# A change to a kernel

A Trainium2 kernel in Tile. Each change is traced through the code before it is run; then its result is given, and at the end why.

## The inputs

From the reference program:

~~~python
D_MODEL = 1024
BATCH = 1
SEQ = 256
DEPTH = 2
D_MIX = D_MODEL
CONV_W = D_MIX // 4
CONV_K = 31
POOL_W = D_MIX // 4
POOL_WINDOWS = (2, 4, 8, 16)
POOL_G = 4
POOL_GW = POOL_W // POOL_G
HEAD_DIM = 64
ATTN_W = D_MIX // 2
N_HEADS = ATTN_W // HEAD_DIM
IDX_HEADS = 4
IDX_DIM = 64
TOPK_MAX = 256
Q_BLOCK = 128
ROPE_THETA = 10000.0
PLE_DIM = 256
EPS = 1e-6
SPLITS = (CONV_W, CONV_W, CONV_W,
          POOL_W, POOL_W,
          ATTN_W, ATTN_W, ATTN_W, ATTN_W,
          IDX_HEADS * IDX_DIM, IDX_DIM, IDX_HEADS)
D_IN = 3 * CONV_W + 2 * POOL_W + 4 * ATTN_W + IDX_HEADS * IDX_DIM + IDX_DIM + IDX_HEADS
CTX_LEN = 256
GRID_W = 64
NEG_INF = -1e30
GLA_HEADS = 6
GLA_DK = 32
GLA_DV = 64
GLA_LOWRANK = 16
GLA_TAU = 16.0
GLA_CHUNK = 16
ROPE_BASE = 10000.0
SC_WIDTH = 256
SC_GROUPS = 4
NA_HEADS = 6
NA_DH = 64
NA_WIN_ROWS = 8
NA_WIN_COLS = 16
FFN_DIM = 2816
GLA_QK = GLA_HEADS * GLA_DK
GLA_V = GLA_HEADS * GLA_DV
NA_W = NA_HEADS * NA_DH
_drawn_inputs = setup_inputs
def setup_inputs(seed=0):
    out = dict(first_inputs(seed))
    for name, value in second_inputs(seed + 1).items():
        if name != "x":
            out[name + "_2"] = value
    return out
def setup_inputs(seed=0):
    import zlib
    import numpy as np
    out = dict(_drawn_inputs(seed))
    spreads = {}
    factors = {'conv_dw_b': 4.73,
     'conv_ln_b': 8.0,
     'conv_pw_b': 5.814,
     'pool_b': 6.271,
     'gla_wg2_fw_2': 2.916,
     'gla_bg_fw_2': 8.0,
     'gla_wg2_bw_2': 2.872,
     'gla_bg_bw_2': 8.0,
     'gla_norm_g_2': 6.386,
     'sc_conv_b_2': 8.0,
     'na_rpb_2': 64.0,
     'ffn_conv_b_2': 7.119,
     'norm_ffn_g_2': 2.962}
    for name, (base, spread) in spreads.items():
        noise = np.random.default_rng([zlib.crc32(name.encode()), seed]).standard_normal(out[name].shape)
        drawn = base * np.exp(spread * noise) if base else spread * noise
        out[name] = __import__('jax').numpy.asarray(drawn.astype(out[name].dtype))
    for name, factor in factors.items():
        out[name] = (out[name] * factor).astype(out[name].dtype)
    return out
~~~

## The kernel

This version passes the check below. Parts that the changes do not touch are left out, as marked.

~~~python
from contextlib import ExitStack
import numpy as np
import concourse.bass as bass
import concourse.tile as tile
from concourse import mybir
F32 = mybir.dt.float32
F32R = mybir.dt.float32r
U32 = mybir.dt.uint32
AF = mybir.ActivationFunctionType
ALU = mybir.AluOpType
AX = mybir.AxisListType
PSUM = bass.MemoryType.PSUM
D = 1024
T = 256
KT = 8
DEPTH = 2
# ... lines 17 to 22 left out
GC = 32
# ... lines 24 to 37 left out
    for k0 in range(0, k, per):
# ... lines 39 to 77 left out
def block1_small(i, a):
    parts = [
# ... lines 80 to 109 left out
        tt, t = np.arange(128)[:, None], np.arange(128)[None, :]
# ... lines 111 to 144 left out
    for half, js in enumerate(up_order()):
# ... lines 146 to 150 left out
def block2_small(i, a):
    cw = a["ffn_conv_w_2"][i]
    parts = [
# ... lines 154 to 186 left out
def consts2():
# ... lines 188 to 197 left out
    for back in range(2):
        m = np.zeros((128, 128 + 2 * nch))
        for i in range(128):
            c0 = i // c * c
# ... lines 202 to 214 left out
    same = j // c == i // c
# ... lines 216 to 222 left out
def layout(a):
    a = {k: np.asarray(v) for k, v in a.items()}
    d = {}
    units = []
# ... lines 227 to 232 left out
    d["units1"] = np.stack(units)
    d["sp1"] = np.stack(sp1)
    d["sw1"] = np.stack([block1_small_w(i, a) for i in range(DEPTH)])
    d["tokb"] = np.stack(tokb)
    d["xT"] = fm(a["x"][0].T, rng(0, T))
    d["pT"] = np.stack([fm(a["p"][i, 0].T, rng(0, T)) for i in range(DEPTH)])
    d["units2"] = np.stack([u for i in range(DEPTH) for u in block2_units(i, a)])
    d["sp2"] = np.stack([block2_small(i, a) for i in range(DEPTH)])
    d["wg2"] = np.stack([gate_weights(i, a) for i in range(DEPTH)])
    d["nab"] = np.stack([na_bias(i, a) for i in range(DEPTH)])
    d["wada"] = a["w_ada_2"].reshape(DEPTH, 8, 128, 6144)
# ... lines 244 to 246 left out
    d["c0"] = consts0()
    d["c1"] = consts1()
    return {k: np.ascontiguousarray(v) for k, v in d.items()}
class Prog:
    def __init__(s, ctx, tc, A, out, dbg=None):
        s.tc, s.nc, s.A, s.out = tc, tc.nc, A, out
        s.dbg = dbg or {}
        s.ctx = ctx
        s.const = ctx.enter_context(tc.tile_pool(name="const", bufs=1))
        s.wp = ctx.enter_context(tc.tile_pool(name="wp", bufs=1))
# ... lines 257 to 263 left out
    def t(s, shape, tag, bufs=1, dt=F32, pool=None):
        return (pool or s.tmp).tile(list(shape), dt, name=s.nm(tag), tag=tag, bufs=bufs)
    def bank(s, tag="ax", bufs=None):
        tag = s.banks.get(tag, tag)
        if not isinstance(tag, str):
            tag, bufs = tag
        return s.ps.tile([128, 512], F32, name=s.nm(tag), tag=tag, bufs=bufs)
    def mm(s, out, lhsT, rhs, start=True, stop=True, **kw):
        s.nc.tensor.matmul(out, lhsT, rhs, start=start, stop=stop, **kw)
    def mm3(s, out, l, r, start, stop):
        s.nc.tensor.matmul(out, l[0], r[0], start=start, stop=False)
        s.nc.tensor.matmul(out, l[0], r[1], start=False, stop=False)
        s.nc.tensor.matmul(out, l[1], r[0], start=False, stop=stop)
    def stt(s, out, a, sc, b, op0, op1):
        s.nc.vector.scalar_tensor_tensor(out, a, sc, b, op0, op1)
    def ts(s, out, a, s1, op0, s2=None, op1=None):
        if s2 is None:
# ... lines 281 to 285 left out
    def a(s, out, in_, func, bias=0.0, scale=1.0, accum=None):
        if accum is None:
            s.nc.scalar.activation(out, in_, func, bias=bias, scale=scale)
        else:
            s.nc.scalar.activation(out, in_, func, bias=bias, scale=scale, accum_out=accum)
    def split(s, hi, lo, src):
        s.nc.scalar.activation(hi, src, AF.Copy)
        s.nc.vector.tensor_sub(lo, src, hi.bitcast(F32))
# ... lines 294 to 298 left out
    def unit(s):
        u, nc = s.u, s.nc
        s.u += 1
        raw = s.wp.tile([128, 1024], F32, name=s.nm("raw"), tag="raw", bufs=4)
        nc.sync.dma_start(raw, s.dram[u])
        hl = s.wp.tile([128, 2, 1024], F32R, name=s.nm("hl"), tag="hl", bufs=s.nhl)
        s.split(hl[:, 0], hl[:, 1], raw)
        return hl
    def add(s, gen, front=False):
# ... lines 308 to 311 left out
    def tick(s, budget=1500.0):
        next(s.fill, None)
        while budget > 0 and s.tasks:
            for g in list(s.tasks):
                try:
                    c = next(g)
                except StopIteration:
                    s.tasks.remove(g)
                    break
                if c is not None:
                    budget -= c
                    break
            else:
                return
    def until(s, d, key):
        while key not in d:
            s.tick(1.0)
    def flush(s):
        while s.tasks:
            next(s.fill, None)
            moved = False
            for g in list(s.tasks):
                try:
                    if next(g) is not None:
# ... lines 336 to 342 left out
    def rstd_cols(s, sums, n, scale, tag="rs", out=None):
        nc = s.nc
        ms = s.t([128, n], tag + "m", 2)
        s.ts(ms, sums, scale, ALU.mult, EPS, ALU.add)
        r = s.t([128, n], tag + "r", 2) if out is None else out
        nc.gpsimd.tensor_tensor(r, ms, s.mhalf[:, :n], ALU.pow)
        return r
    def spread(s, r, n):
        ps = s.bank()
        dg = s.t([128, n, 128], "sq", 2)
        for i in range(n):
            s.ts(dg[:, i], s.ident, r[:, i : i + 1], ALU.mult)
            s.mm(ps[:, i * 128 : i * 128 + 128], s.ones, dg[:, i])
        return ps
# ... lines 357 to 363 stand in the diff
        s.tt(st["acc"], st["acc"], sq, ALU.add)
        if last:
# ... lines 366 to 383 stand in the diff
            nc.sync.dma_start(s.h[:, k : k + 2], xT[:, k : k + 2])
        c0 = s.const.tile([128, 256], F32, name="c0", tag="c0")
        nc.scalar.dma_start(c0, A["c0"])
# ... lines 387 to 393 stand in the diff
        nc.scalar.dma_start(s.x2[:, :, :T], A["ctxT"].rearrange("p (k t) -> p k t", k=KT))
        cc = s.const.tile([128, KT, 2], F32, name="cc", tag="cc")
        nc.scalar.dma_start(cc, A["cc"].rearrange("p (k j) -> p k j", k=KT))
        s.cs = s.const.tile([128, KT, 32], F32, name="cs", tag="cs")
        nc.gpsimd.memset(s.cs, 0.0)
        th = s.const.tile([128, KT, 2], F32, name="cth", tag="cth")
        s.a(th, cc, AF.Tanh, scale=0.5)
        s.ts(cc, cc, 0.5, ALU.mult)
        s.stt(s.cs[:, :, 0:2], th, 1.0, cc, ALU.add, ALU.mult)
        for i in range(DEPTH):
            sp = s.const.tile([128, A["sp2"].shape[2]], F32, name=s.nm("sp2"), tag=f"sp2{i}")
            nc.scalar.dma_start(sp, A["sp2"][i])
            s.sp2.append({n: sp[:, o : o + w] for n, (o, w) in SP2.items()})
    def ada(s, i):
        nc, A = s.nc, s.A
# ... lines 409 to 412 left out
        mod = s.const.tile([128, 48, 2], F32, name=s.nm("mod"), tag=f"mod{i}")
        s.mod.append(mod)
        bias = s.sp2[i]["ada"]
        for rd in range(6):
            ps = s.bank("ada", 1)
            for k in range(KT):
                w = s.t([128, 1024], "wada", 2)
                nc.sync.dma_start(w, A["wada"][i, k, :, rd * 1024 : rd * 1024 + 1024])
                for j in range(4):
                    s.mm(ps[j * 32 : j * 32 + 32, 0:256], s.cs[:, k], w[:, j * 256 : j * 256 + 256],
                         k == 0, k == KT - 1)
                yield 0
            e = s.t([128, 256], "adae", 1)
            s.a(e, ps[:, :256], AF.Copy)
            p2 = s.bank()
            for b in range(2):
                nc.tensor.transpose(p2[:, b * 128 : b * 128 + 128], e[:, b * 128 : b * 128 + 128], s.ident)
            for b in range(2):
                m = slice(rd * 8 + b, rd * 8 + 8, 2)
                s.tt(mod[:, m], p2[:, b * 128 : b * 128 + 128].rearrange("p (j s) -> p j s", s=32)[:, :, 0:2],
                     bias[:, m].unsqueeze(2).to_broadcast([128, 4, 2]), ALU.add)
            yield 0
    def block1(s):
        nc, A = s.nc, s.A
        with ExitStack() as c:
            s.tmp = c.enter_context(s.tc.tile_pool(name="b1", bufs=1))
            s.ps = c.enter_context(s.tc.tile_pool(name="ps1", bufs=1, space=PSUM))
            s.banks = {"mm": ("ax", 7), "ax": ("ax", 7), "ada": ("ada", 1)}
            c1 = s.t([128, 512 + 256 + 12 * 128], "c1")
            s.late = lambda: nc.scalar.dma_start(c1, A["c1"])
            s.cos, s.sin, s.tri = c1[:, 0:256], c1[:, 256:512], c1[:, 512:768]
            s.band = c1[:, 768:].rearrange("p (g j t) -> p g j t", g=4, j=3)
            for i in range(DEPTH):
                s.fill = s.ada(i)
                s.layer1(i)
                for _ in s.fill:
                    pass
            R = s.spread(s.rstd_cols(s.st["ps"][:, 0:2], 2, 1.0 / D), 2)
            s.st = {}
# ... lines 452 to 462 stand in the diff
        s.nc.vector.stream_shuffle(f(sh[:, :n]), f(raw), SHUF)
        cb = s.cos.unsqueeze(1).to_broadcast([128, n, T])
        sb = s.sin.unsqueeze(1).to_broadcast([128, n, T])
        s.tt(raw, raw, cb, ALU.mult)
        s.tt(sh[:, :n], sh[:, :n], sb, ALU.mult)
        s.tt(raw, raw, sh[:, :n], ALU.add)
    def layer1(s, i):
        nc, A = s.nc, s.A
        sp = s.t([128, A["sp1"].shape[2]], "sp1", 2)
        nc.scalar.dma_start(sp, A["sp1"][i])
        P = {n: sp[:, o : o + w] for n, (o, w) in SP1.items()}
        s.P = P
        sw = s.t([128, 640], "sw1", 1)
        nc.scalar.dma_start(sw, A["sw1"][i])
        P["pw"], P["plw"] = sw[:, 0:512], sw[:, 512:640]
        H = {}
        for n in ("b", "lng", "lnb"):
            H[n] = s.t([128, SP1[n][1]], "half" + n, 1)
            s.ts(H[n], P[n], 0.5, ALU.mult)
        tokb = s.t([128, 772], "tokb", 1)
        nc.scalar.dma_start(tokb, A["tokb"][i : i + 1, :].to_broadcast([128, 772]))
        pT = s.t([128, 2, T], "pT", 1)
        nc.scalar.dma_start(pT, A["pT"][i].rearrange("p (k t) -> p k t", k=2))
        pH = s.t([128, 2, T], "pH", 1, F32R)
        pL = s.t([128, 2, T], "pL", 1, F32R)
        h = s.h
        if i == 0:
            s.st = {}
# ... lines 491 to 502 stand in the diff
            j = bi[0]
            bi[0] += 1
            return P["b"][:, j : j + 1], H["b"][:, j : j + 1]
        val = s.t([128, 2, T], "val", 1)
# ... lines 507 to 526 stand in the diff
        us = [s.unit() for _ in range(3)]
        for tt in range(2):
            ps = s.bank("mm", 3)
# ... lines 530 to 540 stand in the diff
        s.add(s.index1(qi, ki, pin, st8), front=True)
        s.add(s.pool1(P, pin, cat, st8))
        qk = []
# ... lines 544 to 550 stand in the diff
            qk.append(raw)
        v = s.t([128, 2, 512], "v", 1)
        pss = [s.bank("mm", 3) for _ in range(2)]
        for uu in range(4):
            hl = s.unit()
            for tt in range(2):
# ... lines 557 to 570 stand in the diff
            s.a(th, ps[:, :T], AF.Tanh, bias=hb, scale=0.5)
            s.a(zh, ps[:, :T], AF.Identity, bias=hb, scale=0.5)
            s.stt(sil[:, j], th, 1.0, zh, ALU.add, ALU.mult)
            if j == 1:
                st8["p"] = sil[:, 0:2]
            if j == 3:
                st8["c"] = sil[:, 2:4]
            if j == 7:
                st8["a"] = sil[:, 4:8]
            s.tick()
# ... lines 581 to 591 stand in the diff
        s.stt(pL, pT, 0.5, pH.bitcast(F32), ALU.mult, ALU.subtract)
        h2 = s.h
# ... lines 594 to 608 stand in the diff
    def conv1(s, i, P, H, u, cat, st8):
        nc = s.nc
        acc = s.t([128, 2, T], "acc", 1)
        for j in range(2):
            s.ts(acc[:, j], u[:, j, 0:T], P["dw"][:, j * CONV_K : j * CONV_K + 1], ALU.mult,
                 P["dwb"][:, j : j + 1], ALU.add)
        for k in range(1, CONV_K):
            for j in range(2):
                c = j * CONV_K + k
                s.stt(acc[:, j], u[:, j, k : k + T], P["dw"][:, c : c + 1], acc[:, j], ALU.mult, ALU.add)
            yield 680
        o256 = s.t([128, 128], "o256", 1)
        s.ts(o256, s.ones, 1.0 / 256, ALU.mult)
        ps = s.bank()
        for j in range(2):
            s.mm(ps[:, :T], o256, acc[:, j], j == 0, j == 1)
        for j in range(2):
            s.tt(acc[:, j], acc[:, j], ps[:, :T], ALU.subtract)
        yield 700
        sq = s.t([128, 2, T], "csq", 1)
        s.a(sq, acc, AF.Square)
        st = s.bank()
        for tt in range(2):
            for j in range(2):
                s.mm(st[:, tt : tt + 1], sq[:, j, tt * 128 : tt * 128 + 128], s.ones[:, 0:1], j == 0, j == 1)
        R = s.spread(s.rstd_cols(st[:, 0:2], 2, 1.0 / 256, "cl"), 2)
        yield 400
        for j in range(2):
            s.tt(acc[:, j], acc[:, j], R[:, :T], ALU.mult)
            th = s.t([128, T], "th", 2)
            s.a(th, acc[:, j], AF.Tanh, bias=H["lnb"][:, j : j + 1], scale=H["lng"][:, j : j + 1])
            s.a(sq[:, j], acc[:, j], AF.Identity, bias=H["lnb"][:, j : j + 1], scale=H["lng"][:, j : j + 1])
            s.stt(sq[:, j], th, 1.0, sq[:, j], ALU.add, ALU.mult)
# ... lines 642 to 644 left out
        pw = P["pw"].rearrange("p (k f) -> p k f", k=2)
        for m in range(2):
            ps = s.bank()
            for j in range(2):
                s.mm(ps[:, :T], pw[:, j, m * 128 : m * 128 + 128], sq[:, j], j == 0, j == 1)
            s.stt(acc[:, m], ps[:, :T], P["pwb"][:, m : m + 1], st8["c"][:, m], ALU.add, ALU.mult)
            s.split(cat[0][:, m], cat[1][:, m], acc[:, m])
            yield 700
    def pool1(s, P, pin, cat, st8):
        for gp in range(2):
            ps = s.bank()
            for gh in range(2):
# ... lines 657 to 659 left out
                s.mm(o[:, 0:128], w[0], s.band[:, g, 0])
                s.mm(o[:, 128:256], w[1], s.band[:, g, 1], True, False)
                s.mm(o[:, 128:256], w[0], s.band[:, g, 2], False, True)
            d = s.t([128, T], "pd", 2)
            s.a(d, ps[:, :T], AF.Copy)
            p2 = [s.bank(), s.bank()]
            y = s.t([128, T], "py", 2)
            for gh in range(2):
                r = slice(gh * 64, gh * 64 + 64)
                s.mm(p2[gh][r, :T], P["plw"][r, gp * 64 : gp * 64 + 64], d[r])
            for gh in range(2):
                r = slice(gh * 64, gh * 64 + 64)
                s.ts(y[r], p2[gh][r, :T], P["plb"][r, gp : gp + 1], ALU.add, P["pls"][r, gp : gp + 1], ALU.mult)
# ... lines 673 to 676 left out
            s.split(cat[0][:, 2 + gp], cat[1][:, 2 + gp], y)
            yield 700
    def index1(s, qi, ki, pin, st8):
        nc = s.nc
        masks = []
        for qt in range(2):
            nk = 128 * (qt + 1)
            qs = slice(qt * 128, qt * 128 + 128)
            sc = s.t([128, T], "isc", 2)
            for hd in range(4):
                r = slice((hd % 2) * 64, (hd % 2) * 64 + 64)
                ps = s.bank()
                s.mm(ps[:, :nk], qi[r, hd // 2, qs], ki[r, 0, :nk])
                rl = s.t([128, T], "irl", 2)
                s.a(rl[:, :nk], ps[:, :nk], AF.Relu, scale=0.125)
                s.stt(sc[:, :nk], rl[:, :nk], pin[:, qt, 256 + hd : 257 + hd],
                      s.tri[:, T - nk :] if hd == 0 else sc[:, :nk], ALU.mult, ALU.add)
# ... lines 694 to 696 left out
            for it in range(TOPK // 8):
                src = sc if it == 0 else wk
                nc.vector.max(m8, src[:, :nk])
                nc.vector.match_replace(wk[:, :nk], m8, src[:, :nk], LOWEST)
                yield 600
            mk = s.t([128, nk], f"imk{qt}", 1)
            s.tt(mk, wk[:, :nk], sc[:, :nk], ALU.not_equal)
# ... lines 704 to 707 left out
    def attn1(s, q, k, v, cat, st8):
# ... lines 709 to 711 left out
        for pr in range(4):
            po = None
            for qt in range(2):
                nk = 128 * (qt + 1)
                qs = slice(qt * 128, qt * 128 + 128)
                S = [s.bank(), s.bank()]
                mx = s.t([128, 2], "amx", 4)
                sm = s.t([128, 2], "asm", 4)
                L = s.t([128, 2, T], "aL", 2)
                for j in range(2):
                    r = slice(j * 64, j * 64 + 64)
                    s.mm(S[j][:, :nk], q[r, pr, qs], k[r, pr, :nk])
                for j in range(2):
                    nc.vector.tensor_tensor_reduce(
                        out=L[:, j, :nk], in0=S[j][:, :nk], in1=st8["m"][qt], scale=0.125, scalar=LOWEST,
                        op0=ALU.add, op1=ALU.max, accum_out=mx[:, j : j + 1])
                s.ts(mx, mx, -1.0, ALU.mult)
                yield 800
                for j in range(2):
                    s.a(L[:, j, :nk], L[:, j, :nk], AF.Exp, bias=mx[:, j : j + 1], accum=sm[:, j : j + 1])
                nc.vector.reciprocal(sm, sm)
                pt = s.bank()
                for j in range(2):
                    s.ts(L[:, j, :nk], L[:, j, :nk], sm[:, j : j + 1], ALU.mult)
# ... lines 736 to 740 left out
                s.a(PT[:, :w], pt[:, :w], AF.Copy)
                if po is None:
                    po = s.bank()
                for j in range(2):
                    hd = pr * 2 + j
                    for kt in range(qt + 1):
                        o = (j * (qt + 1) + kt) * 128
                        s.mm(po[j * 64 : j * 64 + 64, qs], v[:, kt, hd * 64 : hd * 64 + 64], PT[:, o : o + 128],
# ... lines 749 to 754 left out
            s.split(cat[0][:, 4 + pr], cat[1][:, 4 + pr], yc)
            yield 700
    def block2(s):
        nc, A = s.nc, s.A
        with ExitStack() as c:
            s.tmp = c.enter_context(s.tc.tile_pool(name="b2", bufs=1))
            s.ps = c.enter_context(s.tc.tile_pool(name="ps2", bufs=1, space=PSUM))
            s.banks = {"mm": ("mm", 3), "ax": ("ax", 5)}
            c2 = s.t([128, A["c2"].shape[1]], "c2")
            nc.scalar.dma_start(c2, A["c2"])
# ... lines 765 to 767 left out
            s.gm = [c2[:, 512 + i * w : 512 + (i + 1) * w] for i in range(2)]
            o = 512 + 2 * w
            s.gmask = c2[:, o : o + 640].bitcast(U32)
            s.sgn, s.qsc = c2[:, o + 640 : o + 641], c2[:, o + 641 : o + 642]
            s.AT = [s.t([128, 384], f"AT{r}") for r in range(4)]
            for r in range(4):
                nc.gpsimd.memset(s.AT[r], 0.0)
            for i in range(DEPTH):
                s.layer2(i)
            R = s.spread(s.rstd_cols(s.st["ps"][:, 0:2], 2, 1.0 / D), 2)
            for k in range(KT):
# ... lines 779 to 888 stand in the diff
            for u in range(4):
                for t in tp:
# ... lines 891 to 901 stand in the diff
        v = s.big([128, 4, 384])
        glr = s.t([128, 4, 32], "glr", 1, pool=s.mx)
# ... lines 904 to 914 stand in the diff
            s.tt(o[:, T:], o[:, T:], s.cos, ALU.mult)
            s.tt(sh, sh, s.sin, ALU.mult)
            s.tt(o[:, T:], o[:, T:], sh, ALU.add)
            qk[name] = o
            s.tick(2500)
        gw = s.t([33, 384], "wg2", 1, pool=s.mx)
        nc.scalar.dma_start(gw, A["wg2"][i])
        s.add(s.gla(i, P, gw, v, glr, qk, both, c0, st8))
        roped("kA", 0, 128, 1.0)
        roped("B", 0, 128, s.qsc)
        roped("qA", c0, 128, 32.0**-0.5)
        sc = s.t([128, 2, 512], "sco", 1, pool=s.mx)
        ns = n // T
# ... lines 928 to 937 stand in the diff
            vw = lambda ap: ap.rearrange("p (s t) -> p s t", t=T)
            s.tt(pp[:, :ns, 1 : 1 + T], vw(ps[:, :n]), vw(cg[:, :n]), ALU.mult)
            y = s.sl()
            yv = vw(y[:, :n])
            s.a(yv, pp[:, :ns, 1 : 1 + T], AF.Identity, bias=P["scb"][:, j : j + 1], scale=P["scw"][:, 2 + j : 3 + j])
# ... lines 943 to 956 stand in the diff
            s.stt(rs[:, j, c0:], th[:, :n], 1.0, rs[:, j, c0:], ALU.add, ALU.mult)
            s.tick(3000)
        st8["r"] = rs
        nq, nk = [], []
# ... lines 961 to 972 stand in the diff
            s.tick(3500)
# ... lines 974 to 984 stand in the diff
        nch = 128 // GC
        NC = 4 * nch
        tts = [0, 1, 2, 3] if both else [2, 3]
        gt = s.sl()
        nc.gpsimd.memset(gt[32:33], 1.0)
        ps = s.bank()
        for t in range(4):
            nc.tensor.transpose(ps[0:32, t * 128 : t * 128 + 128], glr[:, t], s.ident)
        s.a(gt[0:32], ps[0:32], AF.Copy)
        g, e = s.big([128, 4, 384]), s.big([128, 4, 384])
        for t in range(4):
            ps = s.bank()
            s.mm(ps[:, :384], gt[0:33, t * 128 : t * 128 + 128], gw)
# ... lines 998 to 1000 left out
        s.a(e, e, AF.Exp, scale=-1.0)
        s.a(e, e, AF.Ln, bias=1.0)
        s.tt(g, g, e, ALU.subtract)
# ... lines 1004 to 1011 left out
        for a, (d, off, dup) in enumerate([(0, 0, False), (1, 192, False), (0, 128, True), (1, 320, True)]):
            H = s.t([128, 4, 2 * nch], "gH", 2, pool=mx)
            for tp in ((0, 2) if d == 0 else (0, 2)):
                ps = s.bank()
                for t in (tp, tp + 1):
                    o = slice((t - tp) * w, (t - tp + 1) * w)
                    if dup:
                        for q in range(2):
                            s.mm(ps[q * 64 : q * 64 + 64, o], g[:, t, off : off + 64], s.gm[d])
                    else:
                        s.mm(ps[:, o], g[:, t, off : off + 128], s.gm[d])
                pv = ps[:, : 2 * w].rearrange("p (t w) -> p t w", t=2)
                nc.vector.tensor_copy(H[:, tp : tp + 2], pv[:, :, 128:])
                c = slice(tp * 128, tp * 128 + 256)
                vw = lambda ap: ap.rearrange("p (t w) -> p t w", t=2)
                needq = both or tp == 2
                if not dup:
                    if needq:
                        xq = s.t([128, T], "gx", 2, pool=mx)
                        s.a(vw(xq), pv[:, :, 0:128], AF.Exp)
                        s.tt(Q[a][:, c], qA[:, c], xq, ALU.mult)
                    xk = s.t([128, T], "gx", 2, pool=mx)
                    s.a(vw(xk), pv[:, :, 0:128], AF.Exp, scale=-1.0)
                    s.tt(K[a][:, c], kA[:, c], xk, ALU.mult)
                else:
                    x = s.t([128, T], "gx", 2, pool=mx)
                    s.a(vw(x), pv[:, :, 0:128], AF.Exp, scale=s.sgn)
                    o = slice(d * 64, d * 64 + 64)
# ... lines 1040 to 1044 left out
            D_ = s.t([128, NC], f"gD{a}", 1, pool=mx)
# ... lines 1046 to 1059 left out
        for t in range(4):
            ps = s.bank()
            for a in range(3):
                nc.tensor.transpose(ps[:, a * 128 : a * 128 + 128], K[a][:, t * 128 : t * 128 + 128], s.ident)
            s.a(kt[:, t], ps[:, :384], AF.Copy)
            yield 0
        U = s.t([128, 3, NC, 64], "gU", 1, pool=mx)
        fw = list(range(NC))
        bw = list(range(NC // 2))[::-1] + list(range(NC // 2, NC))[::-1]
        sel = [(0, 0, slice(0, 128)), (2, 0, slice(0, 64)), (1, 1, slice(0, 128)), (2, 1, slice(64, 128))]
        for pos in range(4):
            tb = (1, 0, 3, 2)[pos]
            bk = [s.bank() for _ in range(nch)]
            for c in range(nch):
                rows = slice(c * GC, c * GC + GC)
                for a, d, pr in sel:
                    t = tb if d else pos
                    for hq in range(pr.start // 32, pr.stop // 32):
                        hd = hq if a < 2 else 4 + hq % 2
                        s.mm(bk[c][hq * 32 : hq * 32 + 32, a * 64 : a * 64 + 64],
                             kt[rows, t, a * 128 + hq * 32 : a * 128 + hq * 32 + 32],
                             v[rows, t, hd * 64 : hd * 64 + 64])
            for st in range(nch):
                gs = pos * nch + st
                if gs == NC - 1:
                    break
                for a, d, pr in sel:
                    od = bw if d else fw
                    cur, nx = od[gs], od[gs + 1]
                    kv = bk[cur % nch][pr, a * 64 : a * 64 + 64]
                    if gs == 0:
                        nc.vector.tensor_copy(U[pr, a, nx], kv)
                    else:
                        Da = Dp[a] if a < 2 else Dp[2 + d]
                        s.stt(U[pr, a, nx], U[pr, a, cur], Da[pr, cur : cur + 1], kv, ALU.mult, ALU.add)
# ... lines 1095 to 1099 left out
        for t in tts:
            tc = slice(t * 128, t * 128 + 128)
            for r in range(4):
                ps = s.bank()
                rows = slice(r * 32, r * 32 + 32)
                units = (1, 0, 2) if r < 2 else (0, 1, 2)
                for o, a in enumerate(units):
                    s.mm(ps[:, o * 128 : o * 128 + 128], K[a][rows, tc], Q[a][rows, tc])
                m0 = 256 if r < 2 else 0
# ... lines 1109 to 1123 left out
            with s.tc.manual_schedule(engines={mybir.EngineType.PE}):
                for r in range(4):
                    ps = s.bank()
                    rows = slice(r * 32, r * 32 + 32)
# ... lines 1128 to 1159 left out
    def na(s, i, nq, nk, nv, both, st8):
        nc, A = s.nc, s.A
        mx = s.mx
        out = s.big([128, 3, 512])
        for pr in range(3):
            while len(nq) <= pr or "gla" not in st8:
                yield None
            bias = []
# ... lines 1168 to 1171 left out
            for lat in ((True, False) if both else (True,)):
# ... lines 1173 to 1176 left out
                for qt in range(2):
# ... lines 1178 to 1183 left out
                    sm = s.t([128, 2, 2], "nsm", 2, pool=mx)
# ... lines 1185 to 1203 left out
                    rc = s.t([128, 2], "nrc", 2, pool=mx)
# ... lines 1205 to 1227 left out
def program(ctx, tc, A, out, dbg=None):
# ... lines 1229 to 1250 left out
~~~

## The check

Each version is built for the chip and then run in the instruction-level simulator with its race detector on. The run must end, and the outputs must be finite and agree with the reference within bounds. A version can fail by a data race, a semaphore race, a deadlock, NaN or inf, wrong values, a read of memory that it has not written, or a refusal by the build. The simulator fills memory that was never written with NaN and refuses most reads of bytes that still belong to an earlier tile. Tile gives a tile its slot at its first write; tiles of one tag take their slots in the order in which the code first writes them, while other ready work may be reordered; a deadlock over slots is found when the kernel is built.

## Change 1, to the kernel above

~~~diff
--- before.py
+++ after.py
@@ -357,7 +357,7 @@
     def sumsq_add(s, st, src, n, first, last):
         sq = s.t([128, n * 128], "sq", 2)
         if first:
-            st["acc"] = s.t([128, n * 128], "sqa", 1)
+            st["acc"] = s.t([128, n * 128], "sqa", 2)
             s.a(st["acc"], src, AF.Square)
             return
         s.a(sq, src, AF.Square)
@@ -366,18 +366,22 @@
             st["ps"] = s.bank()
             for i in range(n):
                 s.mm(st["ps"][:, i : i + 1], st["acc"][:, i * 128 : i * 128 + 128], s.ones[:, 0:1])
-    def mtile(s, X, n=T, c0=0, nk=KT, unit=None, off=0, bank=None, ks=None):
+    def mv(s, e, k, c0, n):
+        if n == 2 * T:
+            return s.xx[:, :, e, k, :]
+        return s.xx[:, c0 // T, e, k, c0 % T : c0 % T + n]
+    def mtile(s, c0, n, unit=None, ks=range(KT)):
         hl = unit if unit is not None else s.unit()
-        ps = bank if bank is not None else s.bank("mm", 3)
-        ks = list(ks or range(nk))
+        ps = s.bank("mm", 3)
+        ks = list(ks)
         for k in ks:
-            w = (hl[:, 0, off + k * 128 : off + k * 128 + 128], hl[:, 1, off + k * 128 : off + k * 128 + 128])
-            s.mm3(ps[:, :n], w, (X[0][:, k, c0 : c0 + n], X[1][:, k, c0 : c0 + n]),
-                  k == ks[0], k == ks[-1])
+            w = [hl[:, e, k * 128 : k * 128 + 128] for e in range(2)]
+            s.mm3(ps[:, :n], w, [s.mv(e, k, c0, n) for e in range(2)], k == ks[0], k == ks[-1])
         return ps
     def setup(s):
         nc, A = s.nc, s.A
         s.x2 = s.const.tile([128, KT, 2 * T], F32, name="x2", tag="x2")
+        s.xx = s.const.tile([128, 2, 2, KT, T], F32R, name="xx", tag="xx")
         s.h = s.x2[:, :, T:]
         xT = A["xT"].rearrange("p (k t) -> p k t", k=KT)
         for k in range(0, KT, 2):
@@ -387,7 +391,6 @@
         s.ident, s.ones = c0[:, 0:128], c0[:, 128:256]
         s.mhalf = s.const.tile([128, 32], F32, name="mhalf", tag="mhalf")
         nc.gpsimd.memset(s.mhalf, -0.5)
-        s.sm = s.ctx.enter_context(s.tc.tile_pool(name="sm", bufs=1))
         s.sp2, s.mod = [], []
     def setup2(s):
         nc, A = s.nc, s.A
@@ -452,11 +455,6 @@
             for k in range(KT):
                 s.stt(s.h[:, k], s.h[:, k], s.P["fin"][:, k : k + 1], R[:, :T], ALU.mult, ALU.mult)
                 s.sumsq_add(s.st, s.h[:, k], 2, k == 0, k == KT - 1)
-            st = {}
-            for k in range(KT):
-                s.sumsq_add(st, s.x2[:, k, :T], 2, k == 0, k == KT - 1)
-            s.rctx = s.sm.tile([128, 2], F32, name="rctx", tag="rctx")
-            s.rstd_cols(st["ps"][:, 0:2], 2, 1.0 / D, out=s.rctx)
     def rope(s, raw, n):
         sh = s.t([128, 4, T], "ropes", 1)
         f = lambda x: x.rearrange("p a t -> p (a t)")
@@ -491,12 +489,11 @@
             for k in range(KT):
                 s.sumsq_add(s.st, h[:, k], 2, k == 0, k == KT - 1)
         R = s.spread(s.rstd_cols(s.st["ps"][:, 0:2], 2, 1.0 / D), 2)
-        X = [s.t([128, KT, T], f"n{j}", 1, F32R) for j in range(2)]
         for k in range(KT):
             n = s.t([128, T], "nf", 2)
             s.stt(n, h[:, k], P["g"][:, k : k + 1], R[:, :T], ALU.mult, ALU.mult)
-            s.split(X[0][:, k], X[1][:, k], n)
-        cat = [s.t([128, KT, T], f"cat{j}", 1, F32R) for j in range(2)]
+            s.split(s.xx[:, 1, 0, k], s.xx[:, 1, 1, k], n)
+        cat = [s.xx[:, 0, e] for e in range(2)]
         st8 = {}
         bi = [0]
         def bias():
@@ -507,20 +504,20 @@
         u = s.t([128, 2, T + CONV_K - 1], "u", 1)
         nc.gpsimd.memset(u[:, :, 0 : CONV_K - 1], 0.0)
         for j in range(2):
-            ps = s.mtile(X)
+            ps = s.mtile(T, T)
             s.a(val[:, j], ps[:, :T], AF.Identity, bias=bias()[1], scale=0.5)
             if i == 0 and j == 0:
                 s.late()
             s.tick()
         for j in range(2):
-            ps = s.mtile(X)
+            ps = s.mtile(T, T)
             th = s.t([128, T], "th", 2)
             s.a(th, ps[:, :T], AF.Tanh, bias=bias()[1], scale=0.5)
             s.stt(u[:, j, CONV_K - 1 :], th, 1.0, val[:, j], ALU.add, ALU.mult)
             s.tick()
         s.add(s.conv1(i, P, H, u, cat, st8))
         ki = s.t([128, 1, T], "ki", 1)
-        ps = s.mtile(X)
+        ps = s.mtile(T, T)
         s.a(ki[:, 0], ps[:, :T], AF.Identity, bias=bias()[0])
         s.rope(ki, 1)
         pin = s.t([128, 2, 260], "pin", 1)
@@ -530,11 +527,11 @@
             for k in range(KT):
                 o = (k % 3) * 260
                 w = [us[k // 3][:, j, o : o + 260] for j in range(2)]
-                s.mm3(ps[:, :260], [x[:, k, tt * 128 : tt * 128 + 128] for x in X], w, k == 0, k == KT - 1)
+                s.mm3(ps[:, :260], [s.mv(e, k, T + tt * 128, 128) for e in range(2)], w, k == 0, k == KT - 1)
             s.tt(pin[:, tt], ps[:, :260], tokb[:, :260], ALU.add)
         qi = s.t([128, 2, T], "qi", 1)
         for j in range(2):
-            ps = s.mtile(X)
+            ps = s.mtile(T, T)
             s.a(qi[:, j], ps[:, :T], AF.Identity, bias=bias()[0])
             s.tick()
         s.rope(qi, 2)
@@ -544,7 +541,7 @@
         for nme in ("q", "k"):
             raw = s.t([128, 4, T], nme + "r", 1)
             for j in range(4):
-                ps = s.mtile(X)
+                ps = s.mtile(T, T)
                 s.a(raw[:, j], ps[:, :T], AF.Identity, bias=bias()[0])
                 s.tick()
             s.rope(raw, 4)
@@ -557,14 +554,14 @@
                 for kk in range(2):
                     k = uu * 2 + kk
                     w = [hl[:, j, kk * 512 : kk * 512 + 512] for j in range(2)]
-                    s.mm3(pss[tt], [x[:, k, tt * 128 : tt * 128 + 128] for x in X], w, k == 0, k == KT - 1)
+                    s.mm3(pss[tt], [s.mv(e, k, T + tt * 128, 128) for e in range(2)], w, k == 0, k == KT - 1)
             s.tick()
         for tt in range(2):
             s.tt(v[:, tt], pss[tt], tokb[:, 260:], ALU.add)
         s.add(s.attn1(qk[0], qk[1], v, cat, st8), front=True)
         sil = s.t([128, 8, T], "sil", 1)
         for j in range(8):
-            ps = s.mtile(X)
+            ps = s.mtile(T, T)
             b, hb = bias()
             zh = s.t([128, T], "zh", 2)
             th = s.t([128, T], "th", 2)
@@ -581,11 +578,10 @@
         s.flush()
         s.dump(f"cat{i}", cat[0].bitcast(F32))
         h1 = s.t([128, KT, T], "sil", 1)
-        Y = [s.t([128, KT, T], f"n{j}", 1, F32R) for j in range(2)]
         for m in range(KT):
-            ps = s.mtile(cat)
+            ps = s.mtile(0, T)
             s.tt(h1[:, m], h[:, m], ps[:, :T], ALU.add)
-            s.split(Y[0][:, m], Y[1][:, m], h1[:, m])
+            s.split(s.xx[:, 1, 0, m], s.xx[:, 1, 1, m], h1[:, m])
             s.tick()
         s.dump(f"h1_{i}", h1)
         s.a(pH, pT, AF.Copy, scale=0.5)
@@ -594,15 +590,23 @@
         pu = [s.unit() for _ in range(2)]
         st = {}
         for m in range(KT):
-            pe = s.mtile([pH, pL], nk=2, unit=pu[m // 4], off=(m % 4) * 256, bank=s.bank())
+            pe = s.bank()
+            for k in range(2):
+                o = (m % 4) * 256 + k * 128
+                s.mm3(pe[:, :T], [pu[m // 4][:, e, o : o + 128] for e in range(2)], [pH[:, k], pL[:, k]], k == 0, k == 1)
             ple = s.t([128, T], "ple", 3)
             s.a(ple, pe[:, :T], AF.Copy)
-            ps = s.mtile(Y)
+            ps = s.mtile(T, T)
             th = s.t([128, T], "th", 2)
             s.a(th, ps[:, :T], AF.Tanh, scale=0.5)
             s.stt(th, th, 1.0, ple, ALU.add, ALU.mult)
             s.tt(h2[:, m], h1[:, m], th, ALU.add)
             s.sumsq_add(st, h2[:, m], 2, m == 0, m == KT - 1)
+            if i == DEPTH - 1 and m == 3:
+                sc = {}
+                for k in range(KT):
+                    s.sumsq_add(sc, s.x2[:, k, :T], 2, k == 0, k == KT - 1)
+                s.norm2(0, 0, s.rstd_cols(sc["ps"][:, 0:2], 2, 1.0 / D, "rc"), 1)
             s.tick()
         s.st = st
         s.dump(f"h2_{i}", h2)
@@ -779,110 +783,121 @@
                 y = s.t([128, T], "nf", 2)
                 s.stt(y, s.x2[:, k, T:], s.sp2[0]["fin"][:, k : k + 1], R[:, :T], ALU.mult, ALU.mult)
                 nc.sync.dma_start(s.out[:, k], y)
-    def norm2(s, i, which, r, both, st=None):
+    def cols(s, j):
+        return slice(0, T) if j else slice(T, 2 * T)
+    def norm2(s, i, which, r, j):
         nc = s.nc
         g = s.sp2[i]["gmix" if which == 0 else "gffn"]
         sh, sc = which * 24, which * 24 + 8
         mod = s.mod[i]
-        t0 = 0 if both else 2
-        R = s.spread(r[:, t0:4], 4 - t0)
-        X = [s.t([128, KT, 2 * T], f"n{j}", 1, F32R) for j in range(2)]
-        A = s.t([128, KT, 2], "modA", 2)
-        for j in range(2):
-            s.stt(A[:, :, j], mod[:, sc : sc + 8, j], 1.0, g, ALU.add, ALU.mult)
+        R = s.spread(r, 2)
+        A = s.t([128, KT], "modA", 2)
+        s.stt(A, mod[:, sc : sc + 8, j], 1.0, g, ALU.add, ALU.mult)
         for k in range(KT):
-            for j in ((1, 0) if both else (0,)):
-                c = slice(0, T) if j else slice(T, 2 * T)
-                rc = slice(c.start - t0 * 128, c.stop - t0 * 128)
-                n = s.t([128, T], "nf", 2)
-                s.stt(n, s.x2[:, k, c], A[:, k, j : j + 1], R[:, rc], ALU.mult, ALU.mult)
-                b = mod[:, sh + k, j : j + 1]
-                s.a(X[0][:, k, c], n, AF.Identity, bias=b)
-                s.stt(X[1][:, k, c], n, b, X[0][:, k, c].bitcast(F32), ALU.add, ALU.subtract)
-        return X
-    def residual(s, i, m, ps, g0, both, c0, st, last):
-        mod = s.mod[i]
-        for j in ((1, 0) if both else (0,)):
-            c = slice(0, T) if j else slice(T, 2 * T)
-            s.stt(s.x2[:, m, c], ps[:, c.start - c0 : c.stop - c0], mod[:, g0 + m, j : j + 1], s.x2[:, m, c],
+            n = s.t([128, T], "nf", 2)
+            s.stt(n, s.x2[:, k, s.cols(j)], A[:, k : k + 1], R[:, :T], ALU.mult, ALU.mult)
+            b = mod[:, sh + k, j : j + 1]
+            hi, lo = s.xx[:, 1 - j, 0, k], s.xx[:, 1 - j, 1, k]
+            s.a(hi, n, AF.Identity, bias=b)
+            s.stt(lo, n, b, hi.bitcast(F32), ALU.add, ALU.subtract)
+    def residual(s, i, m, ps, g0, c0, n, st, last):
+        for j in (1, 0):
+            c = s.cols(j)
+            if c.start < c0 or c.stop > c0 + n:
+                continue
+            s.stt(s.x2[:, m, c], ps[:, c.start - c0 : c.stop - c0], s.mod[i][:, g0 + m, j : j + 1], s.x2[:, m, c],
                   ALU.mult, ALU.add)
-        if last:
-            s.sumsq_add(st, s.x2[:, m, c0:], (2 * T - c0) // 128, m == 0, m == KT - 1)
+            if last:
+                s.sumsq_add(st[j], s.x2[:, m, c], 2, m == 0, m == KT - 1)
+    def rows(s, st):
+        return s.rstd_cols(st["ps"][:, 0:2], 2, 1.0 / D)
+    def parts(s, both, ms, hold):
+        if not both:
+            return [(m, T, T) for m in ms]
+        ms = list(ms)
+        tail = ms[len(ms) - hold :]
+        return ([(m, 0, 2 * T) for m in ms[: len(ms) - hold]] + [(m, 0, T) for m in tail]
+                + [(m, T, T) for m in tail])
     def layer2(s, i):
         nc, A = s.nc, s.A
         both = i < DEPTH - 1
         c0 = 0 if both else T
         n = 2 * T - c0
-        P = s.sp2[i]
-        r = s.t([128, 4], "r4", 2)
         if i == 0:
-            s.rstd_cols(s.st["ps"][:, 0:2], 2, 1.0 / D, out=r[:, 2:4])
-            nc.vector.tensor_copy(r[:, 0:2], s.rctx)
-        else:
-            s.rstd_cols(s.st["ps"][:, 0:4], 4, 1.0 / D, out=r)
-        X = s.norm2(i, 0, r, True)
+            s.norm2(0, 0, s.rows(s.st), 0)
         with ExitStack() as c:
             s.mx = c.enter_context(s.tc.tile_pool(name=s.nm("mx"), bufs=1))
-            cat = s.mixers(i, X, both, c0, n)
-            st = {}
-            for m in range(KT):
-                hl = s.unit()
-                ps = s.bank("mm", 3)
-                s.mtile(cat, n, c0, unit=hl, bank=ps, ks=(3, 4, 0, 1, 2, 5, 6, 7))
-                s.residual(i, m, ps, 16, both, c0, st, True)
-            r2 = s.t([128, 4], "r4", 2)
-            t0 = c0 // 128
-            s.rstd_cols(st["ps"][:, 0 : 4 - t0], 4 - t0, 1.0 / D, out=r2[:, t0:4])
+            s.mixers(i, both, c0, n)
+            st = [{}, {}]
+            hl = {}
+            for m, a, w in s.parts(both, range(KT), 4):
+                if m not in hl:
+                    hl[m] = s.unit()
+                ps = s.mtile(a, w, hl[m], ks=(3, 4, 0, 1, 2, 5, 6, 7))
+                s.residual(i, m, ps, 16, a, w, st, True)
+                if m == KT - 1:
+                    s.norm2(i, 1, s.rows(st[0 if a else 1]), 0 if a else 1)
             s.dump(f"xm{i}", s.x2)
-        Y = s.norm2(i, 1, r2, both)
         with ExitStack() as c:
             s.mx = c.enter_context(s.tc.tile_pool(name=s.nm("ffn"), bufs=1))
-            s.ffn(i, Y, both, c0, n)
+            s.ffn(i, both, c0, n)
         s.dump(f"x{i}", s.x2)
-    def ffn(s, i, X, both, c0, n):
+    def ffn(s, i, both, c0, n):
         nc = s.nc
         P = s.sp2[i]
-        ns = n // T
         view = lambda ap: ap.rearrange("p (s t) -> p s t", t=T)
-        def conv(ps, m):
-            y = s.t([128, 2 * T], "y", 6, pool=s.mx)[:, :n]
-            s.a(y, ps[:, :n], AF.Identity, bias=P["fcb"][:, m : m + 1], scale=P["fcw"][:, 44 + m : 45 + m])
-            pv, yv = view(ps[:, :n]), view(y)
+        def conv(ps, m, w):
+            y = s.t([128, 2 * T], "y", 6, pool=s.mx)[:, :w]
+            s.a(y, ps[:, :w], AF.Identity, bias=P["fcb"][:, m : m + 1], scale=P["fcw"][:, 44 + m : 45 + m])
+            pv, yv = view(ps[:, :w]), view(y)
             s.stt(yv[:, :, 1:], pv[:, :, : T - 1], P["fcw"][:, m : m + 1], yv[:, :, 1:], ALU.mult, ALU.add)
             s.stt(yv[:, :, : T - 1], pv[:, :, 1:], P["fcw"][:, 88 + m : 89 + m], yv[:, :, : T - 1], ALU.mult, ALU.add)
             return y
         hid = {}
-        st = None
+        def pair(j, a, w, units):
+            if j not in hid:
+                hid[j] = s.t([128, 2, 2 * T], "hid", 14, F32R, pool=s.mx)
+            ya = conv(s.mtile(a, w, units[0]), j, w)
+            yb = conv(s.mtile(a, w, units[1]), 22 + j, w)
+            th = s.t([128, 2 * T], "fth", 2, pool=s.mx)[:, :w]
+            s.a(th, ya, AF.Tanh, scale=0.5)
+            s.stt(ya, th, 1.0, ya, ALU.add, ALU.mult)
+            s.stt(ya, ya, 0.5, yb, ALU.mult, ALU.mult)
+            h = hid[j][:, :, a : a + w]
+            s.split(h[:, 0], h[:, 1], ya)
+            s.tick(600)
+        st = [{}, {}]
         for half, js in enumerate(up_order()):
+            js = list(js)
+            if both and half == 0:
+                us = {j: [s.unit(), s.unit()] for j in js[:2]}
+                for a in (0, T):
+                    for j in js[:2]:
+                        pair(j, a, T, us[j])
+                js = js[2:]
             for j in js:
-                ya = conv(s.mtile(X, n, c0), j)
-                yb = conv(s.mtile(X, n, c0), 22 + j)
-                th = s.t([128, 2 * T], "fth", 2, pool=s.mx)[:, :n]
-                s.a(th, ya, AF.Tanh, scale=0.5)
-                s.stt(ya, th, 1.0, ya, ALU.add, ALU.mult)
-                s.stt(ya, ya, 0.5, yb, ALU.mult, ALU.mult)
-                hid[j] = s.t([128, 2, 2 * T], "hid", 14, F32R, pool=s.mx)[:, :, :n]
-                s.split(hid[j][:, 0], hid[j][:, 1], ya)
-                s.tick(600)
-            if half:
-                st = {}
-            hl = None
-            for m in range(KT):
+                pair(j, c0, n, [s.unit(), s.unit()])
+            us = {}
+            for m, a, w in s.parts(both, range(KT), 2 if half else 0):
                 ps = s.bank("mm", 3)
                 for k in range(11):
                     b = m * 11 + k
-                    if b % 8 == 0:
-                        hl = s.unit()
-                    w = [hl[:, e, (b % 8) * 128 : (b % 8) * 128 + 128] for e in range(2)]
+                    if b // 8 not in us:
+                        us[b // 8] = s.unit()
+                    hl = us[b // 8]
+                    wt = [hl[:, e, (b % 8) * 128 : (b % 8) * 128 + 128] for e in range(2)]
                     hk = hid[half * 11 + k]
-                    s.mm3(ps[:, :n], w, [hk[:, e] for e in range(2)], k == 0, k == 10)
-                s.residual(i, m, ps, 40, both, c0, st, bool(half))
-        s.st = st
+                    s.mm3(ps[:, :w], wt, [hk[:, e, a : a + w] for e in range(2)], k == 0, k == 10)
+                s.residual(i, m, ps, 40, a, w, st, bool(half))
+                if half and m == KT - 1 and i < DEPTH - 1:
+                    j = 0 if a else 1
+                    s.norm2(i + 1, 0, s.rows(st[j]), j)
+        s.st = st[0]
     def big(s, shape, dt=F32):
         return s.t(shape, "big", 6, dt, pool=s.mx)
     def sl(s, shape=(128, 512), dt=F32):
         return s.t(list(shape), "sl", 11, dt, pool=s.mx)
-    def tokmajor(s, X, cols, tts, outs):
+    def tokmajor(s, cols, tts, outs):
         us = [s.unit() for _ in range(4)]
         for tp in (tts[0:2], tts[2:4]):
             bk = {t: s.bank("mm", 3) for t in tp}
@@ -891,11 +906,11 @@
                     for kk in range(2):
                         k = 2 * u + kk
                         w = [us[u][:, e, kk * cols : kk * cols + cols] for e in range(2)]
-                        s.mm3(bk[t][:, :cols], [x[:, k, t * 128 : t * 128 + 128] for x in X], w, k == 0, k == KT - 1)
+                        s.mm3(bk[t][:, :cols], [s.mv(e, k, t * 128, 128) for e in range(2)], w, k == 0, k == KT - 1)
             for t in tp:
                 outs(t, bk[t])
             s.tick(2000)
-    def mixers(s, i, X, both, c0, n):
+    def mixers(s, i, both, c0, n):
         nc, A = s.nc, s.A
         P = s.sp2[i]
         st8 = {}
@@ -904,11 +919,11 @@
         def ev(t, bk):
             s.a(v[:, t], bk[:, :384], AF.Copy)
             nc.vector.tensor_copy(glr[:, t], bk[:, 384:416])
-        s.tokmajor(X, 416, [0, 1, 2, 3], ev)
+        s.tokmajor(416, [0, 1, 2, 3], ev)
         qk = {}
         def roped(name, m0, w0, scale):
             o = s.sl()
-            ps = s.mtile(X, 2 * T - m0, m0)
+            ps = s.mtile(m0, 2 * T - m0)
             s.a(o[:, m0:], ps[:, : 2 * T - m0], AF.Copy, scale=scale)
             sh = s.t([128, T], "ropes", 1, pool=s.mx)
             nc.vector.stream_shuffle(sh, o[:, T:], SHUF)
@@ -928,10 +943,10 @@
         W = T + 2
         for j in range(2):
             cg = s.sl()
-            ps = s.mtile(X, n, c0)
+            ps = s.mtile(c0, n)
             s.a(cg[:, :n], ps[:, :n], AF.Copy)
             s.tick(2500)
-            ps = s.mtile(X, n, c0)
+            ps = s.mtile(c0, n)
             pp = s.t([128, 2, W], "scp", 1, pool=s.mx)
             nc.gpsimd.memset(pp[:, :, 0:1], 0.0)
             nc.gpsimd.memset(pp[:, :, W - 1 : W], 0.0)
@@ -943,14 +958,14 @@
             s.stt(yv, pp[:, :ns, 0:T], P["scw"][:, j : j + 1], yv, ALU.mult, ALU.add)
             s.stt(yv, pp[:, :ns, 2:], P["scw"][:, 4 + j : 5 + j], yv, ALU.mult, ALU.add)
             s.tick(1500)
-            ps = s.mtile(X, n, c0)
+            ps = s.mtile(c0, n)
             s.tt(sc[:, j, c0:], y[:, :n], ps[:, :n], ALU.mult)
             s.tick(1500)
         nv = s.big([128, 4, 384])
-        s.tokmajor(X, 384, [0, 1, 2, 3], lambda t, bk: s.a(nv[:, t], bk[:, :384], AF.Copy))
+        s.tokmajor(384, [0, 1, 2, 3], lambda t, bk: s.a(nv[:, t], bk[:, :384], AF.Copy))
         rs = s.big([128, 3, 512])
         for j in range(3):
-            ps = s.mtile(X, n, c0)
+            ps = s.mtile(c0, n)
             th = s.sl()
             s.a(th[:, :n], ps[:, :n], AF.Tanh, scale=0.5)
             s.a(rs[:, j, c0:], ps[:, :n], AF.Copy, scale=0.5)
@@ -961,12 +976,12 @@
         st8["nq"], st8["nk"] = nq, nk
         s.add(s.na(i, nq, nk, nv, both, st8))
         for j in range(3):
-            ps = s.mtile(X, 2 * T, 0)
+            ps = s.mtile(0, 2 * T)
             o = s.sl()
             s.a(o, ps, AF.Copy)
             nk.append(o)
             s.tick(3500)
-            ps = s.mtile(X, n, c0)
+            ps = s.mtile(c0, n)
             o = s.sl()
             s.a(o[:, c0:], ps[:, :n], AF.Copy, scale=0.125)
             nq.append(o)
@@ -974,11 +989,10 @@
             if j == 0:
                 s.until(st8, "gla")
         s.flush()
-        cat = [s.t([128, KT, 2 * T], f"n{j}", 1, F32R) for j in range(2)]
         for src, k0, nt in ((sc, 3, 2), (st8["gla"], 0, 3), (st8["na"], 5, 3)):
-            for j in range(nt):
-                s.split(cat[0][:, k0 + j, c0:], cat[1][:, k0 + j, c0:], src[:, j, c0:])
-        return cat
+            for k in range(nt):
+                for j in ((1, 0) if both else (0,)):
+                    s.split(s.xx[:, 1 - j, 0, k0 + k], s.xx[:, 1 - j, 1, k0 + k], src[:, k, s.cols(j)])
     def gla(s, i, P, gw, v, glr, qk, both, c0, st8):
         nc = s.nc
         mx = s.mx
~~~

### Trace

1. Hunks in order.
 - `sumsq_add`: tag `sqa` goes from 1 to 2 buffers.
 - `mv` is new, and `mtile` takes `(c0, n, unit, ks)` and reads `s.xx`. `setup` adds const tile `xx` [128,2,2,8,256] F32R and drops pool `sm`.
 - `block1` drops the `rctx` sums. `layer1` puts X and Y in `xx[:,1]` and `cat` in `xx[:,0]`. The `pe` matmuls are inlined, and at `m == 3` of the last layer the ctx norm is made.
 - `norm2` handles one half j; `residual`, `rows` and `parts` handle halves. `layer2` and `ffn` split their tails.
 - `tokmajor` and `mixers` lose X; the cat splits write `xx`.

2. Indices of `mv`. The axes are (half, e, k, t). For `n == 512` it gives `xx[:, :, e, k, :]`, 2×256 with a half step of 2·8·256 = 4096 elements, under the 16-bit step field, partition from dim 0. Column order is ctx then x, as in `ps[:, :512]`. For (256,256) it is half 1, columns 0:256; for t=3, (384,128), half 1, 128:256. `roped` asks 512 at 0, or 256 at 256. No call crosses a half. The rhs becomes three-dimensional against a flat 512-column output: element counts agree, and one 2 KiB bank still holds the output. Whether the builder wants equal ranks is not printed, so it stays a small risk.

3. Does `cat` sharing `xx` with X lose data in `layer1`? X is written to `xx[:,1]`; the generators write `cat[0][:, m]`, which is `xx[:,0,0,m]`. After `s.flush()`, the h1 loop reads `mtile(0, T)`, half 0, and writes half 1 by `s.split(s.xx[:, 1, 0, m], ...)`. All X readers (mtile, `pin`, `v`) were issued earlier. The generators take q, k, u and pin, not X. Tile orders the write after those reads.

4. The ctx norm at `m == 3`, i = 1. Who still needs `xx[:,0]`? The h1 loop, for all eight m, stands above this loop; `mtile(T, T)` here reads half 1 only. Inputs: `s.mod[0]` was finished by `for _ in s.fill: pass` after layer 0; `s.sp2[0]` and ctx in `x2` come from `setup2`, whose caller is left out, but the earlier code read ctx in this block too and `ada` already reads `sp2`. h2 writes `x2[:, :, T:]`, disjoint from `x2[:, k, :T]`.

5. Slots there. `st["acc"]` is open from m=0 to m=7; `sc["acc"]` opens at m=3. With one `sqa` buffer the second first write would wait for a release behind it; the diff's `"sqa", 2` closes that. PSUM: `ax` has 7; `sc["ps"]` and R are short-lived, and pe plus mtile add two. The later `fin` sums take a freed slot.

6. Block 2 entry: `s.norm2(0, 0, s.rows(s.st), 0)`. `s.st["ps"]` is a bank of the closed pool `ps1`. The old code read the same bank, after the close, as its first step in `layer2`. The new argument is evaluated before `spread` takes its first bank of `ps2`, so the order of read and reuse is kept. It writes `xx[:,1]`, j=0; j=1 was made in step 4.

7. `layer2`, i=0. `parts(True, range(8), 4)` gives (0..3, 0, 512), (4..7, 0, 256), (4..7, 256, 256). `residual` with (0,256): j=1 passes, j=0 has stop 512 > 256 and is skipped. With (256,256): j=1 has start 0 < 256 and is skipped. st[1] and st[0] each get m=0 to 7 once, and `last` fires at m=7. At (7,0,256) `norm2(0,1,...,1)` overwrites `xx[:,0]`; the remaining four tiles read `xx[:,1]`. At (7,256,256) j=0 overwrites that, after its last reader. For i=1, a is 256 and only j=0 runs.

8. Weight slots. Four `hl` tiles, m=4..7, live together. Is `s.nhl`, not printed, enough? `tokmajor` already does `us = [s.unit() for _ in range(4)]` and reads all four for both pairs, so the passing code needs at least four. The ffn head holds `js[:2]` × 2 = 4. In the down tail, m=6,7 use b = 66..87, units 8, 9, 10: three. No unit is fetched between the two tail passes.

9. Unit order. The up units remain j, 22+j in sequence; the first pairs are fetched u0..u3 in that order. Down: `b // 8` first appears at 0, 8, ..., 80, 11 units a half as before. `layer2` fetches one per m. In `layer1` `pu` precedes the eight mtile units.

10. ffn data. `hid[j]` is now full width; both=False writes and reads 256:512, both with a = 256. The first two j write 0:256 then 256:512 of one tile, held in the dict. `conv` with w=256 gives one segment, so edges do not mix. At half 1, (7,0) calls `norm2(1,0,...,1)`: every up `mtile` is earlier, and the down matmuls read `hid`. (7,256) makes j=0. Layer 1 then finds both halves for `kA` and both `tokmajor` calls. `s.st = st[0]` with columns 0:2 fits the final norm.

11. Accumulators in block 2: st[1] then st[0] hold two `sqa` slots at once; the next pair comes after both are reduced. `sq` is now 256 columns, as is `dg` for n=2. The sums bank takes two closed matmuls, columns 0 and 1, neither accumulating onto the other.

12. The cat splits write `xx` after every X reader in `mixers`. For both=False only j=0 is written, and only (m,256,256) is read. `src[:, k, s.cols(j)]` selects columns 0:256 or 256:512 of 512-wide tiles.

13. Space. `xx` is 2·2·8·256·4 = 32768 B in const. Block 1 loses four 8192 B tiles, 32768 B; block 2 loses two of 16384 B, the same. Block 1 grows by 1024 B of `sqa` and a few tiny tags; block 2 shrinks through `sq`. The total cannot be formed.

14. Operand legality: `hi` and `lo` stay F32R in SBUF, written by ScalarE and VectorE as before; `A` is [128,8] against `mod[:, sc:sc+8, j]`, also eight. Left-out uses of `s.sm` are not visible.

15. No fault found. The riskiest access is the early ctx norm into `xx[:,0]`; it is closed by the finished `ps = s.mtile(0, T)` loop above it. What is left is the 1 KiB growth in block 1 and the three-dimensional rhs, both builder matters. The forecast is a pass.

Verdict before the run: it passes the check (chance of passing: 85 in 100).

### Result

The version passed the check.

## Why change 1 passed

A near version deadlocked:

~~~text
DeadlockException: Deadlock detected!
Tile sqa794_4741 (needed by I-4742, InstActivation from kernel.py::288) is waiting for a slot of tag 'sqa' of pool 'b1' (bufs=1); all of that tag's slots are held by sqa769_4593.
Tile hl840_4960 (needed by I-4961, InstActivation from kernel.py::292) is waiting for a slot of tag 'hl' of pool 'wp' (bufs=4); all of that tag's slots are held by hl761_4546, hl819_4822, hl826_4868, hl833_4914.
Tile sq797_4749 (needed by I-4750, InstActivation from kernel.py::288) is waiting for a slot of tag 'sq' of pool 'b1' (bufs=2); all of that tag's slots are held by sq795_4743, sq796_4746.
[cut]
~~~

From that version to this one:

~~~diff
--- before.py
+++ after.py
@@ -358,5 +358,5 @@
         sq = s.t([128, n * 128], "sq", 2)
         if first:
-            st["acc"] = s.t([128, n * 128], "sqa", 1)
+            st["acc"] = s.t([128, n * 128], "sqa", 2)
             s.a(st["acc"], src, AF.Square)
             return
~~~

The easiest place to break is the context sum nested in the last layer's loop. `s.sumsq_add(st, h2[:, m], 2, m == 0, m == KT - 1)` takes an accumulator at m = 0 and reads it until m = 7. At `if i == DEPTH - 1 and m == 3:` a second sum starts in `sc`, so two tiles of tag `sqa` are live together. The line that keeps this right is `st["acc"] = s.t([128, n * 128], "sqa", 2)`.

The near version differs only in having 1 there. Its message says sqa794_4741 waits for a slot of `sqa` (bufs=1), held by sqa769_4593. The latter is likely the `h2` accumulator: its adds for m = 4 to 7 are written after the context sum.

The check states that tiles of one tag are first written in code order, and Tile frees a slot only after its tile's last access. The two `sq` slots, sq795_4743 and sq796_4746, are likely squares for k = 1 and 2, waiting to be added to the blocked accumulator. So k = 3's square waits, and the `h2` squares for m = 4 to 7 queue behind it on the same tag. The `h2` sum cannot finish and release its slot. The stalled `hl` tile is likely a consequence.

On a chip. No chip run of this version is shown, and a pass in the simulator leaves that open.

The trace in hindsight. The forecast was right. Step 5 decided it: it found the accumulator open from m=0 to m=7, the second one opening at m=3, and `"sqa", 2` as the closing line; the near version's deadlock confirms that cause. The pass settles, for the build and the simulator, the builder doubts of step 15, including the 1024 B that the second `sqa` slot adds in block 1 (256 columns of 4 bytes). Step 4 leaned on a left-out caller of `setup2`, steps 8 and 13 on an unprinted `s.nhl` and an unprinted space total, and step 14 on unseen uses of `s.sm`. The message prints bufs=4 for `hl`, which agrees with the four that step 8 needs.

To carry over. When a change starts a second running sum inside the loop of a first one that uses the same helper, count the accumulators live at once against that tag's `bufs`, and check whether the first sum's remaining temporaries queue behind the second's.
